# Third lent weight chunk behind the MoE work area, with attention statistics moved into the arena and the expert output sharing the gate buffer

A Trainium2 kernel in raw Bass, reviewed for correctness before it was run.

## The reference

~~~python
import math
import jax, jax.numpy as jnp
from jax import lax
import numpy as np
D_MODEL = 1024
BATCH = 1
SEQ = 256
DEPTH = 1
GRID_W = 64
MEM_LEN = 256
MEM_HEADS = 4
MEM_HEAD_DIM = 128
HEAD_DIM = 64
NA_HEADS = 8
NA_WIN_ROWS = 8
NA_WIN_COLS = 16
DIL_GROUPS = ((128, 1), (512, 4), (2048, 16))
DIL_HEADS_PER_GROUP = 4
DIL_HEADS = DIL_HEADS_PER_GROUP * len(DIL_GROUPS)
DIL_BLOCK = 128
T5_BUCKETS = 32
T5_MAX_DIST = 1024
N_EXPERTS = 32
TOP_K = 4
D_FF = D_MODEL
SWIGLU_ALPHA = 1.702
SWIGLU_LIMIT = 7.0
MOE_BLOCK = 128
RMS_EPS = 1e-6
NEG_INF = -1e30
N_BRANCH = 3
WIDTH_A = NA_HEADS * HEAD_DIM
WIDTH_B = DIL_HEADS * HEAD_DIM
WIDTH_B_OUT = DIL_HEADS_PER_GROUP * HEAD_DIM
WIDTH_C = MEM_HEADS * MEM_HEAD_DIM
IN_COLS = 3 * WIDTH_A + 3 * WIDTH_B + WIDTH_C + N_BRANCH * D_MODEL
kernel_name = "hybrid_gated_na_dilated_mem_moe_encoder"
def rms_norm(x, g):
    xf = x.astype(jnp.float32)
    y = xf * lax.rsqrt(jnp.mean(xf * xf, axis=-1, keepdims=True) + RMS_EPS)
    return (y * g.astype(jnp.float32)).astype(x.dtype)
def neighbourhood_attention(q, k, v, rpb):
    B, S, H, dh = q.shape
    rows = S // GRID_W
    wr = min(NA_WIN_ROWS, rows)
    wc = NA_WIN_COLS
    qg = q.reshape(B, rows, GRID_W, H, dh)
    kg = k.reshape(B, rows, GRID_W, H, dh)
    vg = v.reshape(B, rows, GRID_W, H, dh)
    col = jnp.arange(GRID_W)
    col_start = jnp.clip(col - wc // 2, 0, GRID_W - wc)
    col_idx = col_start[:, None] + jnp.arange(wc)[None, :]
    dc = col_idx - col[:, None]
    scale = dh ** -0.5
    def one_row(r):
        rs = jnp.clip(r - wr // 2, 0, rows - wr)
        k_rows = lax.dynamic_slice_in_dim(kg, rs, wr, axis=1)
        v_rows = lax.dynamic_slice_in_dim(vg, rs, wr, axis=1)
        k_win = k_rows[:, :, col_idx]
        v_win = v_rows[:, :, col_idx]
        q_r = lax.dynamic_index_in_dim(qg, r, axis=1, keepdims=False)
        s = jnp.einsum('bqhd,bnqchd->bhqnc', q_r, k_win).astype(jnp.float32) * scale
        dr = rs + jnp.arange(wr) - r
        bias = rpb[:, dr[None, :, None] + NA_WIN_ROWS - 1, dc[:, None, :] + NA_WIN_COLS - 1]
        s = s + bias[None].astype(jnp.float32)
        p = jax.nn.softmax(s.reshape(B, H, GRID_W, wr * wc), axis=-1)
        p = p.reshape(B, H, GRID_W, wr, wc).astype(v.dtype)
        return jnp.einsum('bhqnc,bnqchd->bqhd', p, v_win)
    out = lax.map(one_row, jnp.arange(rows))
    return out.transpose(1, 0, 2, 3, 4).reshape(B, S, H * dh)
def t5_bucket(rel):
    half = T5_BUCKETS // 2
    max_exact = half // 2
    ret = jnp.where(rel > 0, half, 0)
    n = jnp.abs(rel)
    nf = jnp.maximum(n, 1).astype(jnp.float32)
    large = max_exact + (jnp.log(nf / max_exact) / math.log(T5_MAX_DIST / max_exact)
                         * (half - max_exact)).astype(jnp.int32)
    large = jnp.minimum(large, half - 1)
    return ret + jnp.where(n < max_exact, n, large)
def dilated_group_attention(q, k, v, t5_bias, window, dil):
    B, S, H, dh = q.shape
    half = (window // 2) // dil
    L = S // dil
    def split(t):
        return t.reshape(B, L, dil, H, dh).transpose(0, 2, 1, 3, 4)
    qs, ks, vs = split(q), split(k), split(v)
    nb = -(-L // DIL_BLOCK)
    Lp = nb * DIL_BLOCK
    nk = DIL_BLOCK + 2 * half
    qs = jnp.pad(qs, ((0, 0), (0, 0), (0, Lp - L), (0, 0), (0, 0)))
    kp = jnp.pad(ks, ((0, 0), (0, 0), (half, Lp - L + half), (0, 0), (0, 0)))
    vp = jnp.pad(vs, ((0, 0), (0, 0), (half, Lp - L + half), (0, 0), (0, 0)))
    key_idx = jnp.arange(nb)[:, None] * DIL_BLOCK + jnp.arange(nk)[None, :]
    kb = kp[:, :, key_idx]
    vb = vp[:, :, key_idx]
    qb = qs.reshape(B, dil, nb, DIL_BLOCK, H, dh)
    s = jnp.einsum('brnqhd,brnkhd->brnhqk', qb, kb).astype(jnp.float32) * (dh ** -0.5)
    qi = jnp.arange(nb)[:, None] * DIL_BLOCK + jnp.arange(DIL_BLOCK)[None, :]
    ki = key_idx - half
    rel = ki[:, None, :] - qi[:, :, None]
    valid = (jnp.abs(rel) <= half) & (ki[:, None, :] >= 0) & (ki[:, None, :] < L)
    bias = t5_bias[t5_bucket(rel * dil)].astype(jnp.float32)
    s = s + bias.transpose(0, 3, 1, 2)[None, None]
    s = jnp.where(valid[None, None, :, None], s, NEG_INF)
    lse = jax.nn.logsumexp(s, axis=-1)
    p = jnp.exp(s - lse[..., None]).astype(v.dtype)
    o = jnp.einsum('brnhqk,brnkhd->brnqhd', p, vb)
    o = o.reshape(B, dil, Lp, H, dh)[:, :, :L].transpose(0, 2, 1, 3, 4).reshape(B, S, H, dh)
    lse = lse.transpose(0, 1, 2, 4, 3).reshape(B, dil, Lp, H)[:, :, :L]
    lse = lse.transpose(0, 2, 1, 3).reshape(B, S, H)
    return o, lse
def dilated_mixture(q, k, v, t5_bias):
    B, S, _, dh = q.shape
    G = DIL_HEADS_PER_GROUP
    outs, lses = [], []
    for gi, (window, dil) in enumerate(DIL_GROUPS):
        sl = slice(gi * G, (gi + 1) * G)
        o, l = dilated_group_attention(q[:, :, sl], k[:, :, sl], v[:, :, sl],
                                       t5_bias[:, sl], window, dil)
        outs.append(o)
        lses.append(l)
    w = jax.nn.softmax(jnp.stack(lses, axis=0), axis=0).astype(q.dtype)
    o = jnp.sum(w[..., None] * jnp.stack(outs, axis=0), axis=0)
    return o.reshape(B, S, G * dh)
def memory_attention(q, mk, mv):
    B, S, H, dh = q.shape
    s = jnp.einsum('bshd,bmhd->bhsm', q, mk).astype(jnp.float32) * (dh ** -0.5)
    p = jax.nn.softmax(s, axis=-1).astype(mv.dtype)
    return jnp.einsum('bhsm,bmhd->bshd', p, mv).reshape(B, S, H * dh)
def moe_ffn(h, router_w, router_b, w_gu, b_gu, w_dn, b_dn):
    N, D = h.shape
    logits = (h @ router_w).astype(jnp.float32) + router_b.astype(jnp.float32)
    top_val, top_idx = lax.top_k(logits, TOP_K)
    top_w = jax.nn.softmax(top_val, axis=-1)
    A = N * TOP_K
    e_flat = top_idx.reshape(-1)
    tok_flat = jnp.repeat(jnp.arange(N, dtype=jnp.int32), TOP_K)
    w_flat = top_w.reshape(-1)
    order = jnp.argsort(e_flat)
    e_sorted = e_flat[order]
    counts = jnp.bincount(e_flat, length=N_EXPERTS)
    starts = jnp.cumsum(counts) - counts
    padded = (counts + MOE_BLOCK - 1) // MOE_BLOCK * MOE_BLOCK
    pad_ends = jnp.cumsum(padded)
    pad_starts = pad_ends - padded
    dest = pad_starts[e_sorted] + (jnp.arange(A) - starts[e_sorted])
    n_slots = (-(-A // MOE_BLOCK)) * MOE_BLOCK + N_EXPERTS * MOE_BLOCK
    n_blocks = n_slots // MOE_BLOCK
    slot_tok = jnp.zeros((n_slots,), jnp.int32).at[dest].set(tok_flat[order])
    slot_w = jnp.zeros((n_slots,), h.dtype).at[dest].set(w_flat[order].astype(h.dtype))
    block_expert = jnp.minimum(
        jnp.searchsorted(pad_ends, jnp.arange(n_blocks) * MOE_BLOCK, side='right'), N_EXPERTS - 1)
    xs = h[slot_tok].reshape(n_blocks, MOE_BLOCK, D)
    def expert_block(args):
        xb, e = args
        gu = xb @ w_gu[e] + b_gu[e]
        g = jnp.minimum(gu[:, :D_FF], SWIGLU_LIMIT)
        u = jnp.clip(gu[:, D_FF:], -SWIGLU_LIMIT, SWIGLU_LIMIT)
        a = (u + 1.0) * (g * jax.nn.sigmoid(SWIGLU_ALPHA * g))
        return a @ w_dn[e] + b_dn[e]
    ys = lax.map(expert_block, (xs, block_expert)).reshape(n_slots, D)
    return jnp.zeros_like(h).at[slot_tok].add(ys * slot_w[:, None])
def setup_inputs(seed: int = 0) -> dict:
    key = jax.random.key(seed)
    ks = jax.random.split(key, 24)
    f32 = jnp.float32
    nrm = lambda k, shape, s: jax.random.normal(k, shape, f32) * s
    L = DEPTH
    return {
        "x": nrm(ks[0], (BATCH, SEQ, D_MODEL), 1.0),
        "mem": nrm(ks[1], (BATCH, MEM_LEN, D_MODEL), 1.0),
        "attn_norm_g": 1.0 + nrm(ks[2], (L, D_MODEL), 0.02),
        "mem_norm_g": 1.0 + nrm(ks[3], (L, D_MODEL), 0.02),
        "w_in": nrm(ks[4], (L, D_MODEL, IN_COLS), D_MODEL ** -0.5),
        "w_mem_kv": nrm(ks[5], (L, D_MODEL, 2 * WIDTH_C), D_MODEL ** -0.5),
        "na_rpb": nrm(ks[6], (L, NA_HEADS, 2 * NA_WIN_ROWS - 1, 2 * NA_WIN_COLS - 1), 0.2),
        "t5_rel_bias": nrm(ks[7], (T5_BUCKETS, DIL_HEADS), 0.2),
        "w_branch_a": nrm(ks[8], (L, WIDTH_A, D_MODEL), WIDTH_A ** -0.5),
        "w_branch_b": nrm(ks[9], (L, WIDTH_B_OUT, D_MODEL), WIDTH_B_OUT ** -0.5),
        "w_branch_c": nrm(ks[10], (L, WIDTH_C, D_MODEL), WIDTH_C ** -0.5),
        "w_out": nrm(ks[11], (L, D_MODEL, D_MODEL), D_MODEL ** -0.5),
        "ffn_norm_g": 1.0 + nrm(ks[12], (L, D_MODEL), 0.02),
        "router_w": nrm(ks[13], (L, D_MODEL, N_EXPERTS), D_MODEL ** -0.5),
        "router_b": nrm(ks[14], (L, N_EXPERTS), 0.01),
        "expert_w_gate_up": nrm(ks[15], (L, N_EXPERTS, D_MODEL, 2 * D_FF), D_MODEL ** -0.5),
        "expert_b_gate_up": nrm(ks[16], (L, N_EXPERTS, 2 * D_FF), 0.02),
        "expert_w_down": nrm(ks[17], (L, N_EXPERTS, D_FF, D_MODEL), D_FF ** -0.5),
        "expert_b_down": nrm(ks[18], (L, N_EXPERTS, D_MODEL), 0.02),
        "final_norm_g": 1.0 + nrm(ks[19], (D_MODEL,), 0.02),
    }
def reference(x, mem, attn_norm_g, mem_norm_g, w_in, w_mem_kv, na_rpb, t5_rel_bias,
              w_branch_a, w_branch_b, w_branch_c, w_out, ffn_norm_g, router_w, router_b,
              expert_w_gate_up, expert_b_gate_up, expert_w_down, expert_b_down, final_norm_g):
    B, S, D = x.shape
    M = mem.shape[1]
    split_points = list(np.cumsum([WIDTH_A, WIDTH_A, WIDTH_A, WIDTH_B, WIDTH_B, WIDTH_B, WIDTH_C])[:])
    for l in range(DEPTH):
        h = rms_norm(x, attn_norm_g[l])
        proj = h @ w_in[l]
        qa, ka, va, qb, kb, vb, qc, gate_logits = jnp.split(proj, split_points, axis=-1)
        qa = qa.reshape(B, S, NA_HEADS, HEAD_DIM)
        ka = ka.reshape(B, S, NA_HEADS, HEAD_DIM)
        va = va.reshape(B, S, NA_HEADS, HEAD_DIM)
        qb = qb.reshape(B, S, DIL_HEADS, HEAD_DIM)
        kb = kb.reshape(B, S, DIL_HEADS, HEAD_DIM)
        vb = vb.reshape(B, S, DIL_HEADS, HEAD_DIM)
        qc = qc.reshape(B, S, MEM_HEADS, MEM_HEAD_DIM)
        gates = jax.nn.sigmoid(gate_logits.astype(jnp.float32)).astype(x.dtype)
        gates = gates.reshape(B, S, N_BRANCH, D)
        m = rms_norm(mem, mem_norm_g[l])
        mk, mv = jnp.split(m @ w_mem_kv[l], 2, axis=-1)
        mk = mk.reshape(B, M, MEM_HEADS, MEM_HEAD_DIM)
        mv = mv.reshape(B, M, MEM_HEADS, MEM_HEAD_DIM)
        y_a = neighbourhood_attention(qa, ka, va, na_rpb[l]) @ w_branch_a[l]
        y_b = dilated_mixture(qb, kb, vb, t5_rel_bias) @ w_branch_b[l]
        y_c = memory_attention(qc, mk, mv) @ w_branch_c[l]
        merged = gates[:, :, 0] * y_a + gates[:, :, 1] * y_b + gates[:, :, 2] * y_c
        x = x + merged @ w_out[l]
        h = rms_norm(x, ffn_norm_g[l])
        y = moe_ffn(h.reshape(B * S, D), router_w[l], router_b[l], expert_w_gate_up[l],
                    expert_b_gate_up[l], expert_w_down[l], expert_b_down[l])
        x = x + y.reshape(B, S, D)
    return rms_norm(x, final_norm_g)
_drawn_inputs = setup_inputs
def setup_inputs(seed=0):
    import zlib
    import numpy as np
    out = dict(_drawn_inputs(seed))
    spreads = {}
    factors = {'mem_norm_g': 5.021,
     'expert_b_gate_up': 5.124,
     'expert_b_down': 5.932,
     'final_norm_g': 8.055,
     'na_rpb': 2.867,
     't5_rel_bias': 6.426,
     'router_b': 3.416}
    for name, (base, spread) in spreads.items():
        noise = np.random.default_rng([zlib.crc32(name.encode()), seed]).standard_normal(out[name].shape)
        drawn = base * np.exp(spread * noise) if base else spread * noise
        out[name] = __import__('jax').numpy.asarray(drawn.astype(out[name].dtype))
    for name, factor in factors.items():
        out[name] = (out[name] * factor).astype(out[name].dtype)
    return out
~~~

## The kernel before

This version passed the check below.

Parts that the change does not touch are left out, as marked.

~~~python
import math
from contextlib import ExitStack
import numpy as np
import concourse.bass as bass
from concourse import mybir
F32 = mybir.dt.float32
F32R = mybir.dt.float32r
I32 = mybir.dt.int32
ALU = mybir.AluOpType
ACT = mybir.ActivationFunctionType
AX_X = mybir.AxisListType.X
P = 128
D = 1024
KC = D // P
S = 256
T = S // P
MEM = 256
GRID_W, WIN_COLS, WIN_ROWS = 64, 16, 8
NA_HEADS, HD = 8, 64
DIL = (1, 4, 16)
DIL_WINDOW = (128, 512, 2048)
GROUP_HEADS = 4
DIL_HEADS = GROUP_HEADS * len(DIL)
MEM_HEADS, MEM_HD = 4, 128
T5_BUCKETS, T5_MAX_DIST = 32, 1024
EXPERTS, TOP_K = 32, 4
ALPHA, LIMIT, EPS = 1.702, 7.0, 1e-6
NEG = -1e30
SENTINEL = -3e38
REPLACED = -3.2e38
NO_SLOT = 4096.0
BLK = 64
CHUNK = 2048
RING = 20
FRONT_RING = 6
SPLIT_SLOT = 6
SCORE_SLOT = 8
SECOND_SPLIT_SLOT = 10
FRONT_SLOT = 12
FRONT_WORK = 22784
LATE_PARTS = (39, 41)
IMAGES = 3
EXPERT_CHUNKS = 12
MAX_OVERFLOW = S * TOP_K // BLK
REL = 2 * S
IMG = 2 * P + 2
SLOTS_W = 256
FRONT = ([("mem", i) for i in range(4)] + [("in", i) for i in (15, 16)] + [("in", i) for i in range(15)]
         + [("in", i) for i in range(17, 21)]
         + [("branch_a", 0), ("in", 25), ("in", 26), ("branch_a", 1), ("in", 27), ("branch_c", 0), ("in", 28),
            ("branch_c", 1), ("in", 21), ("branch_b", 0), ("in", 22), ("in", 23), ("in", 24)]
         + [("out", i) for i in range(4)])
NF = len(FRONT)
OUT0 = NF - 4
LAST_A, ONLY_B = FRONT.index(("branch_a", 1)), FRONT.index(("branch_b", 0))
WIDE = (("mem", 2), ("in", 4), ("in", 12), ("in", 17), ("in", 19), ("in", 25))
WIDE_FIRST = [i for i, chunk in enumerate(FRONT) if chunk in WIDE]
WIDE_LAST = [i + 1 for i in WIDE_FIRST]
assert all(FRONT[i + 1] == (FRONT[i][0], FRONT[i][1] + 1) for i in WIDE_FIRST)
PLAIN = [sum(not kind.startswith("branch") for kind, _ in FRONT[:i]) for i in range(NF + 1)]
MERGE_BANK = (6, 7, 2, 3)
UNITS = [("C", 0, 0), ("C", 1, 0)] + [("A", j, 0) for j in range(4)] + [("B", j, g) for j in range(2) for g in range(3)]
NU = len(UNITS)
OUTPUT_OF = [0, 1, 2, 3, 4, 5, 6, 6, 6, 7, 7, 7]
LAST_OF_B = (8, 11)
SCALE_AT = {2: 0, 3: 1, 4: 2, 5: 3, 6: 4, 7: 5, 8: 6, 11: 7}
TURN_LAG, PV_LAG = 3, 4
WARM = 18
STEP_AFTER = {6: 0, 7: 1, 10: 2, 11: 3, 12: 4, 13: 5, 18: 6, 19: 7, 20: 8, 22: 9, 23: 10, 24: 11, 27: 12, 28: 13, 29: 14,
              30: 15}
T5_STORE_AFTER = 11
STEP_SLOT = {s: i for i, s in STEP_AFTER.items()}
DOWN_BIAS_AT = {9: (0, 0), 10: (0, 1), 11: (1, 0), 12: (1, 1)}
IMAGE_AFTER = {u: 9 if u < 2 + IMAGES else STEP_SLOT[u - IMAGES] + FRONT_RING for u in range(2, NU)}
EARLY_AFTER = {36: 0, 38: 4, 39: 6, 40: 8, 41: 10}
FIRST_LAP = {2: 38, 12: 38, 14: 40, 18: 41, 16: NF}
FIRST_LONG = 4
LENT_TO = 5
LENT = (EXPERT_CHUNKS * LENT_TO + 2, EXPERT_CHUNKS * LENT_TO + 3)
QK_DONE, QKV_DONE = {"C": 6, "A": 10, "B": 18}, {"C": 6, "A": 12, "B": 21}
QKT = {0: 0, 1: 2, 2: 4, 3: 6, 6: 8, 7: 10, 8: 12, 9: 14, 10: 16, 11: 18, 15: 20, 16: 22}
V_COL = {4: 0, 5: 256, 12: 512, 13: 768, 14: 1024}
Q_SCALE = {0: HD ** -0.5, 1: HD ** -0.5, 6: HD ** -0.5, 7: HD ** -0.5, 8: HD ** -0.5,
           15: MEM_HD ** -0.5, 16: MEM_HD ** -0.5}
GATE_BRANCH = {**{i: (1, i - 17) for i in range(17, 21)}, **{i: (0, i - 25) for i in range(25, 29)},
               **{i: (1, i - 21) for i in range(21, 25)}}
def own_parity(u):
    kind, _, g = UNITS[u]
    return kind == "B" and g > 0
def image_rows(u):
    kind, j, g = UNITS[u]
# ... lines 92 to 98 left out
PART_PAIRS = ((0, 0), (1, 0), (0, 1))
def output_blocks(o):
    kind, j, _ = UNITS[last_unit_of(o)]
    return {"C": (20 + 2 * j, 2), "A": (j, 1), "B": (16 + j, 1)}[kind]
def gate_up_chunk(n):
    return EXPERT_CHUNKS * n - 4 if n else 0
def down_chunk(n):
    return gate_up_chunk(n + 1) + KC if n + 1 < EXPERTS else EXPERT_CHUNKS * EXPERTS - 4
def transfers():
    short, long, down = [(j, 2) for j in range(0, KC, 2)], [(0, 4), (4, 4)], [(KC, 2), (KC + 2, 2)]
    end_down = [(KC, 2), (KC + 2, 1), (KC + 3, 1)]
    order = [(0, *t) for t in short]
    for n in range(1, EXPERTS):
        lent = [(0, 4), (4, 2), (6, 1), (7, 1)]
        order += [(n, *t) for t in (lent if n == LENT_TO else long if FIRST_LONG <= n < EXPERTS - 1 else short)]
        order += [(n - 1, *t) for t in (down if n < EXPERTS - 1 else end_down)]
    order += [(EXPERTS - 1, *t) for t in end_down]
    c, out = 0, {}
    for e, j, m in order:
        out[c] = (e, j, m)
        c += m
    return out
TRANSFERS = transfers()
def last_unit_of(o):
    return max(u for u in range(NU) if OUTPUT_OF[u] == o)
def build(nc, t):
    w_in = t["w_in"].rearrange("l (k p) c -> (l p) k c", p=P)
    w_mem = t["w_mem_kv"].rearrange("l (k p) c -> (l p) k c", p=P)
    w_out = t["w_out"].rearrange("l (k p) c -> (l p) k c", p=P)
    w_br = {b: t[f"w_{b}"].rearrange("l (k p) c -> (l p) k c", p=P) for b in ("branch_a", "branch_b", "branch_c")}
    w_gu = t["expert_w_gate_up"].rearrange("l e (p a) c -> (l e) p (a c)", p=P)
    w_dn = t["expert_w_down"].rearrange("l e (k p a) c -> (l e) p k (a c)", p=P, a=4)
    b_gu = t["expert_b_gate_up"]
    na_rows = t["na_rows"]
    t5_scratch = nc.dram_tensor("t5_scratch", [DIL_HEADS, REL], F32, kind="Internal").ap()
    with ExitStack() as ctx:
        def sb(name, shape, dt=F32):
            return ctx.enter_context(nc.sbuf_tensor(name, shape, dt))
        def sem(name):
            return ctx.enter_context(nc.semaphore(name))
        ident = sb("ident", [P, P])
        g_rows = sb("g_rows", [4 * KC, P])
        g_cols = sb("g_cols", [P, 4 * KC])
        eps = sb("eps", [P, 1])
        x = sb("x_tokens", [P, T, D])
        xn = sb("x_normed", [P, T, D])
        hHL = sb("h_T_parts", [P, 2, KC, S], F32R)
        h_at = nc.sbuf_base - 2 * KC * S * 4
        until_ranked = sb("until_ranked", [P, 512])
        rw = until_ranked[:, 0:KC * EXPERTS].rearrange("p (k e) -> p k e", k=KC)
        earlier, ones = until_ranked[:, 256:256 + P], until_ranked[:, 256 + P:512]
        rb = sb("router_b_sb", [P, EXPERTS])
        stack4 = sb("stack4", [P, EXPERTS])
        pick_raw = sb("pick_raw", [P, 2, EXPERTS + 1])
        sumsq = sb("sumsq", [P, 4, T])
        rstd = sb("rstd", [P, 4, T])
        row_max = sb("row_max", [P, NU, 4])
        neg_max = sb("neg_max", [P, 8, 4])
        exp_sum = sb("exp_sum", [P, NU, 4])
        inv_sum = sb("inv_sum", [P, 8, 4])
        ovf = sb("ovf", [P, MAX_OVERFLOW + 1], I32)
        b_tmp = sb("b_tmp", [P, 2, 4])
        base = -(-nc.sbuf_base // 64) * 64
        FRONT0, MOE0 = FRONT_SLOT * CHUNK, RING * CHUNK
        arena = nc.alloc_sbuf_tensor_at("arena", [P, FRONT0 + FRONT_WORK], F32, offset=base)
        ring = arena[:, 0:RING * CHUNK].rearrange("p (r c) -> p r c", r=RING)
        def split_at(name, at, *dims):
            return nc.alloc_sbuf_tensor_at(name, [P, *dims], F32R, offset=base + 4 * at)
        def area(off, *dims):
            n = int(np.prod(dims))
            assert off + n <= FRONT0 + FRONT_WORK
            flat = arena[:, off:off + n]
            if len(dims) == 2:
                return flat.rearrange("p (a b) -> p a b", a=dims[0])
            if len(dims) == 3:
                return flat.rearrange("p (a b c) -> p a b c", a=dims[0], b=dims[1])
            if len(dims) == 4:
                return flat.rearrange("p (a b c d) -> p a b c d", a=dims[0], b=dims[1], c=dims[2])
            return flat
        pT = area(FRONT0, 2, 2, 2, S)
        image = area(FRONT0 + 2048, IMAGES, 2, IMG)
        na_mask = area(FRONT0 + 2048 + IMAGES * 2 * IMG, 4, GRID_W // 2)
        v = area(FRONT0 + 4352, T, 1280)
        mv = area(FRONT0 + 6912, T, MEM_HEADS * MEM_HD)
        qkT = area(FRONT0 + 8192, 24, S)
        mkT = area(FRONT0 + 14336, MEM_HEADS, MEM)
        scaled_ident = area(FRONT0 + 15360, 2, 4, P)
        gates = area(FRONT0 + 16384, T, D)
        onehot = area(FRONT0 + 4352, REL)[0:T5_BUCKETS + 3, :]
        t5_in = area(FRONT0 + 4864, DIL_HEADS)[0:T5_BUCKETS + 3, :]
        mem_raw = area(FRONT0, T, D)
        mem_n = area(FRONT0 + 16384, T, D)
        t5_rows = area(FRONT0 + 16384, REL)[0:DIL_HEADS, :]
        scores = ring[:, SCORE_SLOT:SCORE_SLOT + 2, :].rearrange("p a (b h t k) -> p (a b) h t k", b=2, h=2, t=2)
        w_parts = [split_at("w_parts", SPLIT_SLOT * CHUNK, 2, CHUNK), split_at("w_parts_odd", SECOND_SPLIT_SLOT * CHUNK, 2, CHUNK)]
        qkP = split_at("attention_parts", FRONT0 + 8192, 24, S)
        mkP = split_at("memory_parts", FRONT0 + 14336, MEM_HEADS, MEM)
        mergedHL = split_at("merged_T_parts", FRONT0 + 18688, 2, KC, S)
        mHL = split_at("mem_T_parts", FRONT0 + 8192, 2, KC, MEM)
        late_parts = nc.alloc_sbuf_tensor_at("late_parts", [P, 2, CHUNK], F32R, offset=h_at)
        def parts_at(i):
            return late_parts[:] if i in LATE_PARTS else w_parts[i % 2][:]
# ... lines 201 to 205 left out
        XT = nc.alloc_sbuf_tensor_at("gathered_T", [P, 2, KC, 2 * BLK], F32, offset=h_at)
        bias_raw = nc.alloc_sbuf_tensor_at("bias_raw", [P, 2, 512], F32, offset=h_at + 4 * 2 * KC * 2 * BLK)
        bias_parts = nc.alloc_sbuf_tensor_at("bias_parts", [P, 2, 512], F32R, offset=h_at + 4 * (2 * KC * 2 * BLK + 2 * 512))
        place = [MOE0]
        def moe(*dims):
            at = place[0]
            place[0] += int(np.prod(dims))
            return area(at, *dims)
        x1T = area(MOE0, KC, S)
        sq_tmp = xn[:, :, 0:SLOTS_W]
        P_pair, PW = moe(T, 2 * BLK), moe(T, 2 * BLK)
        WT = moe(2, S)
        ends_le = area(place[0], MAX_OVERFLOW, EXPERTS)
        gate_c, up_c = moe(512), moe(512)
        iota, part_sums = moe(BLK), moe(T, 4)
        assert place[0] <= FRONT0 + 18688
        router_parts = area(place[0], S)
        sig = moe(512)
        y_sb, aT = moe(512), moe(4, P)
        wT_sel = moe(S)[0:EXPERTS, :]
        pick = split_at("pick", place[0], 2, 2 * BLK)
        moe(2 * 2 * BLK)
        until_routed = area(place[0], 512)
        logits, top8, replaced = moe(T, 40), moe(T, 8), moe(T, 40)
        mask, neg_top = moe(T, EXPERTS), moe(T)
        prob, prob_m, w_sum, w_inv = moe(T, EXPERTS), moe(T, EXPERTS), moe(T), moe(T)
        tmp_a, tmp_b, count = moe(T, EXPERTS), moe(T, EXPERTS), moe(EXPERTS)
        w_sel, keys = moe(T, EXPERTS), moe(T, EXPERTS + 4)
        okeys = moe(T, EXPERTS)
        extra, ends = moe(EXPERTS), moe(EXPERTS)
        ovf_f = moe(MAX_OVERFLOW)
        final_g, far_iota, b_dn = x[:, 0, :], x[:, 1, :], x[0:EXPERTS, 1, :]
        final = xn[:]
        ps = ctx.enter_context(nc.psum_tensor("ps", [P, 8, 512], F32))
        landed = [sem(f"landed{i}") for i in range(RING)]
        lent_in = {c: sem(f"lent_in{c}") for c in LENT}
        sums_open = sem("sums_open")
        first_in, t5_in_done, consts_in = sem("first_in"), sem("t5_in_done"), sem("consts_in")
        mem_in = [sem(f"mem_in{i}") for i in range(T)]
        x_in = sem("x_in")
        t5_saved = sem("t5_saved")
        image_in = [sem(f"image_in{i}") for i in range(IMAGES)]
        iota_in, b_dn_in, final_g_in = sem("iota_in"), sem("b_dn_in"), sem("final_g_in")
        branch_evac = sem("branch_evac")
# ... lines 250 to 277 left out
        gate_ready, gu_drained, sig_ready = sem("gate_ready"), sem("gu_drained"), sem("sig_ready")
        prod_ready, act_ready = sem("prod_ready"), sem("act_ready")
        aT_ps, aT_ready, y_ready = sem("aT_ps"), sem("aT_ready"), sem("y_ready")
        sums_done = sem("sums_done")
        final_ready, half_squares, half_mean = sem("final_ready"), sem("half_squares"), sem("half_mean")
        dve_chain = sem("dve_chain")
        eps_ready = sem("eps_ready")
        block = ctx.enter_context(nc.Block())
        def front_landed(eng, i):
            eng.wait_ge(landed[i % FRONT_RING], 16 * (i // FRONT_RING + 1))
        def ring_slot(c):
            return (c + SCORE_SLOT) % RING
        def front_fills(r):
            return len(range(r, NF, FRONT_RING)) if r < FRONT_RING else 0
        x_flat = x[:].rearrange("p t c -> p (t c)")
        bias_flat = bias_raw[:].rearrange("p b c -> p (b c)")
        lent_pieces = {LENT[0]: [bias_flat[:, 0:512], bias_flat[:, 512:1024], until_ranked[:], until_routed],
                       LENT[1]: [x_flat[:, 512 * i:512 * (i + 1)] for i in range(4)]}
        def piece(c, i):
            return lent_pieces[c][i] if c in LENT else ring[:, ring_slot(c), 512 * i:512 * (i + 1)]
        def fills_through(c):
            return front_fills(ring_slot(c)) + sum(ring_slot(b) == ring_slot(c) for b in TRANSFERS if b <= c and b not in LENT)
        ALL_CHUNKS = EXPERTS * EXPERT_CHUNKS
        def overflow_fills(j):
            return front_fills(ring_slot(j)) + sum(ring_slot(c) == ring_slot(j) for c in TRANSFERS if c not in LENT) + 1
        def by_row(dst, tt):
            return dst[:, tt, :].rearrange("p (a q) -> p a q", a=KC)
        def rows_of(src, tt):
            return src[:, tt, :].rearrange("p (q a) -> p a q", a=KC)
        def bcast(ap, axis, n):
            dims = [list(d) for d in ap.ap]
            return bass.AP(ap.tensor, ap.offset, dims[:axis] + [[0, n]] + dims[axis:])
        def reversed_tiles(ap):
            dims = [list(d) for d in ap.ap]
            step, n = dims[-1]
            return bass.AP(ap.tensor, ap.offset + (P - 1) * step, dims[:-1] + [[P * step, n // P], [-step, P]])
        def output_parts(o):
            b, n = output_blocks(o)
# ... lines 316 to 322 left out
        def _(sp):
            def load_weights(e, j, m, r):
                if j < KC:
                    src = w_gu[bass.ds(e, 1), :, j * CHUNK:(j + m) * CHUNK].rearrange("o p c -> (o p) c")
                else:
                    first = (j - KC) % 2 * CHUNK
                    src = w_dn[bass.ds(e, 1), :, (j - KC) // 2, first:first + m * CHUNK].rearrange("o p c -> (o p) c")
                sp.dma_start(ring[:, r:r + m, :].rearrange("p r c -> p (r c)"), src).then_inc(landed[r], 16)
            for tt in range(T):
# ... lines 332 to 334 left out
            for i in range(NF):
# ... lines 336 to 344 left out
                if i in WIDE_FIRST or i in WIDE_LAST:
                    late = int(i in WIDE_LAST)
                    first = (n - late) * SLOTS_W
                    src = {"mem": w_mem, "in": w_in}[kind][:, 4 * late:4 * late + 4, first:first + 2 * SLOTS_W]
                    dst = dst.rearrange("p (k c) -> p k c", k=4)
                elif kind in ("mem", "in", "out"):
# ... lines 351 to 360 left out
                if i in EARLY_AFTER:
                    if i == 36:
                        sp.wait_ge(pv_done, NU)
                    if i == 38:
                        sp.wait_ge(branch_evac, 4)
                    if i == 40:
                        sp.wait_ge(chunk_used, ONLY_B + 1)
                    c = EARLY_AFTER[i]
                    load_weights(*TRANSFERS[c], ring_slot(c))
                if i == FRONT_RING - 1:
                    sp.dma_start(na_mask[:], t["na_mask"]).then_inc(consts_in, 16)
# ... lines 372 to 374 left out
                    sp.dma_start(rw, t["router_w"].rearrange("l (k p) e -> (l p) k e", p=P)).then_inc(consts_in, 16)
                    sp.dma_start(rb[:], bass.AP(t["router_b"].tensor, 0, [[0, P], [1, EXPERTS]])).then_inc(consts_in, 16)
                if i == T5_STORE_AFTER:
                    sp.wait_ge(t5_copied, 1)
                    sp.dma_start(t5_scratch, t5_rows).then_inc(t5_saved, 16)
                    sp.wait_ge(t5_saved, 16)
                for u in range(2, NU):
                    if i != IMAGE_AFTER[u]:
                        continue
                    if u - 2 >= IMAGES:
                        sp.wait_ge(scores_drained, u - IMAGES + 1)
                    row = image_rows(u)
                    rows, row = (na_rows, row) if row < NA_HEADS else (t5_scratch, row - NA_HEADS)
                    sp.dma_start(image[:, (u - 2) % IMAGES], bass.AP(rows.tensor, row * REL, [[2, P], [REL, 2], [1, IMG]])
                                 ).then_inc(image_in[(u - 2) % IMAGES], 16)
            def load_bias():
                for part in range(2):
                    for h in range(2):
                        row = EXPERTS * (2 * part + h)
                        sp.dma_start(bias_raw[row:row + EXPERTS], b_gu[0].rearrange("e (b h c) -> h e b c", b=2, h=2)[h]
                                     ).then_inc(bias_in, 16)
            sp.wait_ge(merged_ready, 4)
            sp.dma_start(iota, bass.AP(t["iota"].tensor, 0, [[0, P], [1, BLK]])).then_inc(iota_in, 16)
            for c, used in FIRST_LAP.items():
                sp.wait_ge(chunk_used, used)
                if used == NF:
                    load_bias()
                load_weights(*TRANSFERS[c], ring_slot(c))
            def lend(c, first, n, place):
                e, j, _ = TRANSFERS[c]
                src = w_gu[bass.ds(e, 1), :, j * CHUNK + 512 * first:j * CHUNK + 512 * (first + n)].rearrange("o p c -> (o p) c")
                sp.dma_start(place, src).then_inc(lent_in[c], 16)
            sp.wait_ge(normed, 3)
            sp.wait_ge(tile_normed, 1)
            sp.wait_ge(sums_open, 1)
            lend(LENT[1], 0, 4, x_flat)
            lend(LENT[0], 2, 1, until_ranked[:])
            sp.wait_ge(bias_ready, 1)
            lend(LENT[0], 0, 2, bias_flat)
            for c, (_, _, m) in TRANSFERS.items():
                if c < RING or c in LENT:
                    continue
                sp.wait_ge(chunk_used, NF + c - RING + m)
                load_weights(*TRANSFERS[c], ring_slot(c))
                if c == RING:
                    sp.wait_ge(routed, 1)
                    lend(LENT[0], 3, 1, until_routed)
                if c == gate_up_chunk(LENT_TO + 2):
                    assert c - RING + m > LENT[1]
                    sp.dma_start(b_dn, t["expert_b_down"].rearrange("l e c -> (l e) c")).then_inc(b_dn_in, 16)
                    sp.dma_start(final_g, bass.AP(t["final_norm_g"].tensor, 0, [[0, P], [1, D]])).then_inc(final_g_in, 16)
            sp.wait_ge(routed, 1)
            n_over = sp.value_load(ovf[0:1, MAX_OVERFLOW:MAX_OVERFLOW + 1], min_val=0, max_val=MAX_OVERFLOW)
            with sp.If(0 < n_over):
                sp.dma_start(far_iota, bass.AP(t["iota"].tensor, 0, [[0, P], [1, D]])).then_inc(iota_in, 16)
                with sp.Fori(0, MAX_OVERFLOW) as b:
                    with sp.If(b < n_over):
                        e_b = sp.value_load(ovf[0:1, bass.ds(b, 1)], min_val=0, max_val=EXPERTS - 1)
                        sp.wait_ge(chunk_used, b * EXPERT_CHUNKS + (NF + ALL_CHUNKS))
                        for j in range(0, EXPERT_CHUNKS, 2):
                            load_weights(e_b, j, 2, ring_slot(j))
            for tt in range(T):
# ... lines 437 to 440 left out
        def _(pool):
            for i in range(NF):
                if i:
                    front_landed(pool, i)
                for h in range(2):
                    half = slice(h * CHUNK // 2, (h + 1) * CHUNK // 2)
                    pool.wait_ge(high_ready, 2 * i + h + 1)
                    last = nc.gpsimd.tensor_tensor(parts_at(i)[:, 1, half], ring[:, i % FRONT_RING, half],
# ... lines 449 to 453 left out
        def _(pe):
# ... lines 455 to 616 left out
            for i, (kind, n) in enumerate(FRONT):
# ... lines 618 to 626 left out
                if kind.startswith("branch"):
                    pe.wait_ge(scores_drained, NU)
                    if i - PLAIN[i]:
                        pe.wait_ge(branch_evac, i - PLAIN[i])
# ... lines 631 to 696 left out
            open_with_x(1, 0).then_inc(sums_open, 1)
            def gather_half(half, width, bank=3):
                for k in range(4):
                    for tt in range(T):
# ... lines 701 to 703 left out
            def scatter(wt_slot, by_bank=None):
                for tt in range(T):
                    for hn in range(2):
                        if by_bank and tt + hn:
                            last.then_inc(by_bank, 1)
                        last = mm(ps[:, 4 + 2 * tt + hn, :], WT[64 * hn:64 * hn + 64, wt_slot, tt * P:(tt + 1) * P],
                                  y_sb[64 * hn:64 * hn + 64, :], False, False, skip_group_check=True)
                if by_bank:
                    last.then_inc(by_bank, 1)
            def bias_rows(pick_slot, first=True):
                for b in range(2):
                    mm(ps[:, b, :], pick[:, pick_slot, :], bias_parts[:, b, :], first, False, skip_group_check=True)
            def gate_up(weights, k, xt, first=False):
                for b in range(2):
                    for h in range(2):
                        last = mm(ps[64 * h:64 * h + 64, b, :], xt[:, k, :],
                                  weights(2 * b + h), first, k == KC - 1,
                                  skip_group_check=True)
                last.then_inc(chunk_used, 1)
# ... lines 723 to 726 left out
            def turn_act():
                for f in range(4):
                    last = nc.tensor.transpose(ps[:, 2, f * P:(f + 1) * P], sig.rearrange("p (q f) -> p f q", f=4)[:, f, :], ident[:])
                last.then_inc(aT_ps, 1)
            def down(slot, j, bank):
                for kk in range(2):
                    k = 2 * (j - KC) + kk
                    for hn in range(2):
                        last = mm(ps[64 * hn:64 * hn + 64, bank, :], aT[:, k % 4, BLK * (k // 4):BLK * (k // 4) + BLK],
                                  ring[:, slot, kk * D + 512 * hn:kk * D + 512 * (hn + 1)],
                                  k == 0, k == KC - 1)
# ... lines 738 to 741 left out
                                    ).then_inc(wT_ps if tt else WT_ps, 1)
            def add_down_bias(tt, hn):
                pe.wait_ge(b_dn_in, 16)
                mm(ps[:, 4 + 2 * tt + hn, :], wT_sel[:, tt * P:(tt + 1) * P], b_dn[:, 512 * hn:512 * (hn + 1)],
                   False, False, skip_group_check=True)
            pe.wait_ge(P_ready, 1)
            pe.wait_ge(normed, 3)
            pe.wait_ge(tile_normed, 1)
            gather_half(0, 2 * BLK)
            gather_half(1, 2 * BLK, 2)
            def weights_landed(c):
                if c in LENT:
                    pe.wait_ge(lent_in[c], {LENT[0]: 48, LENT[1]: 16}[c])
                else:
                    pe.wait_ge(landed[ring_slot(c)], 16 * fills_through(c))
            def down_products(n, bank):
                pe.wait_ge(aT_ready, n + 1)
                for j in range(KC, EXPERT_CHUNKS):
                    c = down_chunk(n) + j - KC
                    if c in TRANSFERS:
                        weights_landed(c)
                    down(ring_slot(c), j, bank)
            for n in range(EXPERTS):
                xt = XT[:, n // 2 % 2, :, BLK * (n % 2):BLK * (n % 2) + BLK]
                if n:
# ... lines 767 to 774 left out
                for k in range(KC):
                    c = gate_up_chunk(n) + k
                    if c in TRANSFERS:
                        weights_landed(c)
                    if n == 0 and k == 4:
                        pe.wait_ge(XT_ready, 2)
                    gate_up(lambda i: piece(c, i), k, xt, n == 0 and k == 0)
                    if k == 3:
# ... lines 783 to 789 left out
                        if n >= 2:
                            pe.wait_ge(y_ready, n - 1)
                            scatter((n - 2) % 2)
                        if n in DOWN_BIAS_AT:
                            add_down_bias(*DOWN_BIAS_AT[n])
                        if n >= 1:
                            pe.wait_ge(PW_ready, n)
# ... lines 797 to 854 left out
        def _(act):
            def square_sums(src, junk, m, arrive=None):
# ... lines 857 to 862 left out
                nc.scalar.activation(rstd[:, m, :], sumsq[:, m, :], ACT.Sqrt, scale=1.0 / D, bias=eps[:, 0:1]
                                     ).then_inc(std_ready, 1)
            def high_of_turned(parts, turn_no, gain, banks, first=0):
                for q, bank in enumerate(banks, first):
                    act.wait_ge(turned, 4 * turn_no + q + 1)
# ... lines 868 to 912 left out
            for i, (kind, n) in enumerate(FRONT):
# ... lines 914 to 956 left out
                if i in STEP_AFTER:
                    s = STEP_AFTER[i]
                    u = s - TURN_LAG
                    if 0 <= u < NU:
# ... lines 961 to 964 left out
                        nc.scalar.copy(pT[:, u % 2, 1, 0:k], ps[:, 7, 0:k * S].rearrange("p (k q) -> p k q", k=k)).then_inc(pT_act, 1)
                    if s < NU and s == last_unit_of(OUTPUT_OF[s]):
                        for w in range(NU):
                            if OUTPUT_OF[w] == OUTPUT_OF[s] and w not in LAST_OF_B:
                                exps(w)
                    u = s - PV_LAG
                    if 0 <= u < NU and u == last_unit_of(OUTPUT_OF[u]):
                        o = OUTPUT_OF[u]
                        act.wait_ge(pv_done, u + 1)
# ... lines 974 to 998 left out
            nc.scalar.copy(bias_parts[:], bias_raw[:]).then_inc(bias_high, 1)
            def move_gathered(half, xt, width, count_before, bank=3):
                act.wait_ge(gathered, count_before + 1)
                for k in range(4):
                    c = 4 * half + k
                    last = nc.scalar.mul(xt[:, c, 0:width], ps[:, bank, k * P:k * P + width],
                                         g_cols[:, 3 * KC + c:3 * KC + c + 1])
                last.then_inc(XT_ready, 1)
            for half in range(2):
                move_gathered(half, XT[:, 0], 2 * BLK, half, 3 - half)
            def move_weights(n, wt_slot):
                act.wait_ge(WT_ps, n + 2)
                nc.scalar.copy(WT[:, wt_slot, :], ps[:, 3, 0:S]).then_inc(WT_ready, 1)
            def sigmoid(n):
                act.wait_ge(gate_ready, n + 1)
                nc.scalar.activation(sig, gate_c, ACT.Sigmoid, scale=ALPHA).then_inc(sig_ready, 1)
            def move_down(chunks, bank):
                act.wait_ge(chunk_used, chunks + NF)
                nc.scalar.copy(y_sb, ps[:, bank, :]).then_inc(y_ready, 1)
            for n in range(EXPERTS):
                if n:
                    move_weights(n - 1, (n - 1) % 2)
                if n + 2 < EXPERTS:
                    move_gathered(n % 2, XT[:, (n // 2 + 1) % 2], 2 * BLK, n + 2)
                sigmoid(n)
                if n:
                    move_down(down_chunk(n - 1) + 4, 3)
            move_weights(EXPERTS - 1, (EXPERTS - 1) % 2)
            n_over = act.value_load(ovf[0:1, MAX_OVERFLOW:MAX_OVERFLOW + 1], min_val=0, max_val=MAX_OVERFLOW)
            with act.If(0 < n_over):
                with act.Fori(0, MAX_OVERFLOW) as b:
                    with act.If(b < n_over):
                        for half in range(2):
                            move_gathered(half, XT[:, 0], BLK, b * 2 + (EXPERTS + half))
                        move_weights(b + EXPERTS, 1)
                        sigmoid(b + EXPERTS)
                        move_down(b * EXPERT_CHUNKS + (ALL_CHUNKS + EXPERT_CHUNKS), 3)
            nc.scalar.activation(b_tmp[:, 0, 0:1], eps[:], ACT.Sqrt)
            for tt in range(T):
                for h in range(2):
                    cols = slice(512 * h, 512 * h + 512)
                    act.wait_ge(sums_done, 2 * tt + h + 1)
                    last = nc.scalar.activation(final[:, tt, cols], ps[:, 4 + 2 * tt + h, :], ACT.Square,
                                                accum_out=part_sums[:, tt, h:h + 1])
                    last.then_inc(half_squares, 1)
                act.wait_ge(half_squares, 2 * tt + 2)
                act.wait_ge(half_mean, tt + 1)
                nc.scalar.activation(rstd[:, 3, tt:tt + 1], part_sums[:, tt, 1:2], ACT.Sqrt, scale=1.0 / D,
                                     bias=sumsq[:, 3, tt:tt + 1]).then_inc(std_ready, 1)
        @block.vector
        def _(dve):
# ... lines 1050 to 1055 left out
            def normalise(src, dst, m):
# ... lines 1057 to 1060 left out
                last.then_inc(normed, 1)
            def low_of_turned(parts, turn_no, gain, banks, first=0):
                for q, bank in enumerate(banks, first):
                    dve.wait_ge(h_high, 4 * turn_no + q + 1)
                    high = parts[:, 0, 2 * q:2 * q + 2, :].bitcast(F32)
                    src = ps[:, bank, :].rearrange("p (k t) -> p k t", k=2)
                    if gain is None:
                        last = vec.tensor_tensor(parts[:, 1, 2 * q:2 * q + 2, :], src, high, ALU.subtract)
# ... lines 1069 to 1098 left out
            for i, (kind, n) in enumerate(FRONT):
# ... lines 1100 to 1128 left out
                if i in STEP_AFTER:
                    s = STEP_AFTER[i]
                    if s < NU:
# ... lines 1132 to 1161 left out
                        if s == last_unit_of(o):
                            top = row_max[:, s, :]
                            if kind_u == "B":
                                top = b_tmp[:, 0, :]
                                link(vec.tensor_reduce(top, row_max[:, s - 2:s + 1, :].rearrange("p u c -> p c u"), AX_X, ALU.max))
                            vec.tensor_scalar(neg_max[:, o, :], top, -1.0, None, ALU.mult).then_inc(max_ready, 1)
                    u = s - TURN_LAG
                    if 0 <= u < NU:
# ... lines 1170 to 1255 left out
            def pick_rows(pick_slot, e):
                vec.tensor_copy(pick[:, pick_slot, :].rearrange("p (h s) -> p h s", h=2),
                                bcast(pick_raw[:, :, e].rearrange("p h o -> p (h o)"), 2, BLK)).then_inc(pick_ready, 1)
            def expert(n, key_tile, slots, e, chunks, pick_next=None):
                dve.wait_ge(WT_ps, n + 1)
                for tt in range(T):
# ... lines 1262 to 1264 left out
                if pick_next is not None:
                    pick_rows(pick_next, slice(n + 1, n + 2))
                dve.wait_ge(chunk_used, chunks)
                vec.tensor_scalar(gate_c, ps[:, 0, :], LIMIT, None, ALU.min).then_inc(gate_ready, 1)
                vec.tensor_scalar(up_c, ps[:, 1, :], -LIMIT, LIMIT, ALU.max, ALU.min).then_inc(gu_drained, 1)
                dve.wait_ge(gate_ready, n + 1)
                dve.wait_ge(gu_drained, n + 2)
                vec.scalar_tensor_tensor(up_c, up_c, 1.0, gate_c, ALU.add, ALU.mult).then_inc(prod_ready, 1)
                dve.wait_ge(prod_ready, n + 1)
                dve.wait_ge(sig_ready, n + 1)
                vec.tensor_tensor(sig, up_c, sig, ALU.mult).then_inc(act_ready, 1)
                dve.wait_ge(aT_ps, n + 1)
                vec.tensor_copy(aT, ps[:, 2, :].rearrange("p (f s) -> p f s", f=4)).then_inc(aT_ready, 1)
            for n in range(EXPERTS):
                if n % 2 == 0 and n + 2 < EXPERTS:
# ... lines 1280 to 1284 left out
                expert(n, keys, iota[:, 0:BLK], slice(n, n + 1), NF + gate_up_chunk(n) + KC,
                       (n + 1) % 2 if n + 1 < EXPERTS else None)
            dve.wait_ge(chunk_used, ALL_CHUNKS + NF)
            vec.tensor_copy(y_sb, ps[:, 0, :]).then_inc(y_ready, 1)
            dve.wait_ge(routed, 1)
            n_over = dve.value_load(ovf[0:1, MAX_OVERFLOW:MAX_OVERFLOW + 1], min_val=0, max_val=MAX_OVERFLOW)
# ... lines 1291 to 1323 left out
def constants():
# ... lines 1325 to 1342 left out
    return {"pick": pick.reshape(P, 2, EXPERTS + 1), "bucket_onehot": onehot, "group_of_head": group, "na_mask": na_mask, "ident": np.eye(P, dtype=np.float32),
            "stack4": np.tile(np.eye(EXPERTS, dtype=np.float32), (4, 1)),
            "earlier": np.triu(np.ones((P, P), np.float32), 1), "iota": np.arange(D, dtype=np.float32)}
_DIRECT = ["x", "mem", "w_in", "w_mem_kv", "t5_rel_bias", "w_branch_a", "w_branch_b", "w_branch_c", "w_out", "router_w",
           "router_b", "expert_w_gate_up", "expert_b_gate_up", "expert_w_down", "expert_b_down", "final_norm_g"]
def kernel(**inputs):
# ... lines 1349 to 1362 left out
    t = {n: nc.dram_tensor(f"in_{n}", a.shape, mybir.dt.from_np(a.dtype), kind="ExternalInput").ap()
         for n, a in arrays.items()}
    t["out"] = nc.dram_tensor("out_0", (1, S, D), F32, kind="ExternalOutput").ap()
# ... lines 1366 to 1369 left out
~~~

## The change

The change prefetches one more expert weight chunk outside the ring. Three chunks of expert 6 (73, 74, 75) now land in memory whose front-phase use has ended, instead of two chunks of expert 5. Room for the third, `behind_work`, comes from moving the softmax statistics into an unused gap of the front area and letting `y_sb` share `gate_c`. A wait on `prod_ready` keeps the down-product copy from overwriting gate values still in use, and the down-bias additions move one expert later.

~~~diff
--- before.py
+++ after.py
@@ -36,9 +36,9 @@
 SPLIT_SLOT = 6
 SCORE_SLOT = 8
 SECOND_SPLIT_SLOT = 10
 FRONT_SLOT = 12
-FRONT_WORK = 22784
+FRONT_WORK = 23024
 LATE_PARTS = (39, 41)
 IMAGES = 3
 EXPERT_CHUNKS = 12
 MAX_OVERFLOW = S * TOP_K // BLK
@@ -69,15 +69,15 @@
 STEP_AFTER = {6: 0, 7: 1, 10: 2, 11: 3, 12: 4, 13: 5, 18: 6, 19: 7, 20: 8, 22: 9, 23: 10, 24: 11, 27: 12, 28: 13, 29: 14,
               30: 15}
 T5_STORE_AFTER = 11
 STEP_SLOT = {s: i for i, s in STEP_AFTER.items()}
-DOWN_BIAS_AT = {9: (0, 0), 10: (0, 1), 11: (1, 0), 12: (1, 1)}
+DOWN_BIAS_AT = {10: (0, 0), 11: (0, 1), 12: (1, 0), 13: (1, 1)}
 IMAGE_AFTER = {u: 9 if u < 2 + IMAGES else STEP_SLOT[u - IMAGES] + FRONT_RING for u in range(2, NU)}
 EARLY_AFTER = {36: 0, 38: 4, 39: 6, 40: 8, 41: 10}
 FIRST_LAP = {2: 38, 12: 38, 14: 40, 18: 41, 16: NF}
 FIRST_LONG = 4
-LENT_TO = 5
-LENT = (EXPERT_CHUNKS * LENT_TO + 2, EXPERT_CHUNKS * LENT_TO + 3)
+LENT_TO = 6
+LENT = tuple(EXPERT_CHUNKS * LENT_TO + j for j in (1, 2, 3))
 QK_DONE, QKV_DONE = {"C": 6, "A": 10, "B": 18}, {"C": 6, "A": 12, "B": 21}
 QKT = {0: 0, 1: 2, 2: 4, 3: 6, 6: 8, 7: 10, 8: 12, 9: 14, 10: 16, 11: 18, 15: 20, 16: 22}
 V_COL = {4: 0, 5: 256, 12: 512, 13: 768, 14: 1024}
 Q_SCALE = {0: HD ** -0.5, 1: HD ** -0.5, 6: HD ** -0.5, 7: HD ** -0.5, 8: HD ** -0.5,
@@ -108,9 +108,9 @@
     short, long, down = [(j, 2) for j in range(0, KC, 2)], [(0, 4), (4, 4)], [(KC, 2), (KC + 2, 2)]
     end_down = [(KC, 2), (KC + 2, 1), (KC + 3, 1)]
     order = [(0, *t) for t in short]
     for n in range(1, EXPERTS):
-        lent = [(0, 4), (4, 2), (6, 1), (7, 1)]
+        lent = [(0, 4), (4, 1), (5, 1), (6, 1), (7, 1)]
         order += [(n, *t) for t in (lent if n == LENT_TO else long if FIRST_LONG <= n < EXPERTS - 1 else short)]
         order += [(n - 1, *t) for t in (down if n < EXPERTS - 1 else end_down)]
     order += [(EXPERTS - 1, *t) for t in end_down]
     c, out = 0, {}
@@ -151,12 +151,8 @@
         stack4 = sb("stack4", [P, EXPERTS])
         pick_raw = sb("pick_raw", [P, 2, EXPERTS + 1])
         sumsq = sb("sumsq", [P, 4, T])
         rstd = sb("rstd", [P, 4, T])
-        row_max = sb("row_max", [P, NU, 4])
-        neg_max = sb("neg_max", [P, 8, 4])
-        exp_sum = sb("exp_sum", [P, NU, 4])
-        inv_sum = sb("inv_sum", [P, 8, 4])
         ovf = sb("ovf", [P, MAX_OVERFLOW + 1], I32)
         b_tmp = sb("b_tmp", [P, 2, 4])
         base = -(-nc.sbuf_base // 64) * 64
         FRONT0, MOE0 = FRONT_SLOT * CHUNK, RING * CHUNK
@@ -177,8 +173,11 @@
             return flat
         pT = area(FRONT0, 2, 2, 2, S)
         image = area(FRONT0 + 2048, IMAGES, 2, IMG)
         na_mask = area(FRONT0 + 2048 + IMAGES * 2 * IMG, 4, GRID_W // 2)
+        stats_at = FRONT0 + 4096
+        row_max, exp_sum = area(stats_at, NU, 4), area(stats_at + 64, NU, 4)
+        neg_max, inv_sum = area(stats_at + 128, 8, 4), area(stats_at + 192, 8, 4)
         v = area(FRONT0 + 4352, T, 1280)
         mv = area(FRONT0 + 6912, T, MEM_HEADS * MEM_HD)
         qkT = area(FRONT0 + 8192, 24, S)
         mkT = area(FRONT0 + 14336, MEM_HEADS, MEM)
@@ -220,9 +219,9 @@
         iota, part_sums = moe(BLK), moe(T, 4)
         assert place[0] <= FRONT0 + 18688
         router_parts = area(place[0], S)
         sig = moe(512)
-        y_sb, aT = moe(512), moe(4, P)
+        y_sb, aT = gate_c, moe(4, P)
         wT_sel = moe(S)[0:EXPERTS, :]
         pick = split_at("pick", place[0], 2, 2 * BLK)
         moe(2 * 2 * BLK)
         until_routed = area(place[0], 512)
@@ -233,8 +232,10 @@
         w_sel, keys = moe(T, EXPERTS), moe(T, EXPERTS + 4)
         okeys = moe(T, EXPERTS)
         extra, ends = moe(EXPERTS), moe(EXPERTS)
         ovf_f = moe(MAX_OVERFLOW)
+        behind_work = area(FRONT0 + FRONT_WORK - CHUNK, CHUNK)
+        assert place[0] <= FRONT0 + FRONT_WORK - CHUNK
         final_g, far_iota, b_dn = x[:, 0, :], x[:, 1, :], x[0:EXPERTS, 1, :]
         final = xn[:]
         ps = ctx.enter_context(nc.psum_tensor("ps", [P, 8, 512], F32))
         landed = [sem(f"landed{i}") for i in range(RING)]
@@ -290,9 +291,10 @@
         def front_fills(r):
             return len(range(r, NF, FRONT_RING)) if r < FRONT_RING else 0
         x_flat = x[:].rearrange("p t c -> p (t c)")
         bias_flat = bias_raw[:].rearrange("p b c -> p (b c)")
-        lent_pieces = {LENT[0]: [bias_flat[:, 0:512], bias_flat[:, 512:1024], until_ranked[:], until_routed],
+        lent_pieces = {LENT[2]: [behind_work[:, 512 * i:512 * (i + 1)] for i in range(4)],
+                       LENT[0]: [bias_flat[:, 0:512], bias_flat[:, 512:1024], until_ranked[:], until_routed],
                        LENT[1]: [x_flat[:, 512 * i:512 * (i + 1)] for i in range(4)]}
         def piece(c, i):
             return lent_pieces[c][i] if c in LENT else ring[:, ring_slot(c), 512 * i:512 * (i + 1)]
         def fills_through(c):
@@ -394,17 +396,18 @@
                         sp.dma_start(bias_raw[row:row + EXPERTS], b_gu[0].rearrange("e (b h c) -> h e b c", b=2, h=2)[h]
                                      ).then_inc(bias_in, 16)
             sp.wait_ge(merged_ready, 4)
             sp.dma_start(iota, bass.AP(t["iota"].tensor, 0, [[0, P], [1, BLK]])).then_inc(iota_in, 16)
+            def lend(c, first, n, place):
+                e, j, _ = TRANSFERS[c]
+                src = w_gu[bass.ds(e, 1), :, j * CHUNK + 512 * first:j * CHUNK + 512 * (first + n)].rearrange("o p c -> (o p) c")
+                sp.dma_start(place, src).then_inc(lent_in[c], 16)
             for c, used in FIRST_LAP.items():
                 sp.wait_ge(chunk_used, used)
                 if used == NF:
                     load_bias()
                 load_weights(*TRANSFERS[c], ring_slot(c))
-            def lend(c, first, n, place):
-                e, j, _ = TRANSFERS[c]
-                src = w_gu[bass.ds(e, 1), :, j * CHUNK + 512 * first:j * CHUNK + 512 * (first + n)].rearrange("o p c -> (o p) c")
-                sp.dma_start(place, src).then_inc(lent_in[c], 16)
+            lend(LENT[2], 0, 4, behind_work)
             sp.wait_ge(normed, 3)
             sp.wait_ge(tile_normed, 1)
             sp.wait_ge(sums_open, 1)
             lend(LENT[1], 0, 4, x_flat)
@@ -750,9 +753,9 @@
             gather_half(0, 2 * BLK)
             gather_half(1, 2 * BLK, 2)
             def weights_landed(c):
                 if c in LENT:
-                    pe.wait_ge(lent_in[c], {LENT[0]: 48, LENT[1]: 16}[c])
+                    pe.wait_ge(lent_in[c], {LENT[0]: 48, LENT[1]: 16, LENT[2]: 16}[c])
                 else:
                     pe.wait_ge(landed[ring_slot(c)], 16 * fills_through(c))
             def down_products(n, bank):
                 pe.wait_ge(aT_ready, n + 1)
@@ -1011,19 +1014,20 @@
                 nc.scalar.copy(WT[:, wt_slot, :], ps[:, 3, 0:S]).then_inc(WT_ready, 1)
             def sigmoid(n):
                 act.wait_ge(gate_ready, n + 1)
                 nc.scalar.activation(sig, gate_c, ACT.Sigmoid, scale=ALPHA).then_inc(sig_ready, 1)
-            def move_down(chunks, bank):
+            def move_down(chunks, bank, n):
                 act.wait_ge(chunk_used, chunks + NF)
+                act.wait_ge(prod_ready, n + 1)
                 nc.scalar.copy(y_sb, ps[:, bank, :]).then_inc(y_ready, 1)
             for n in range(EXPERTS):
                 if n:
                     move_weights(n - 1, (n - 1) % 2)
                 if n + 2 < EXPERTS:
                     move_gathered(n % 2, XT[:, (n // 2 + 1) % 2], 2 * BLK, n + 2)
                 sigmoid(n)
                 if n:
-                    move_down(down_chunk(n - 1) + 4, 3)
+                    move_down(down_chunk(n - 1) + 4, 3, n)
             move_weights(EXPERTS - 1, (EXPERTS - 1) % 2)
             n_over = act.value_load(ovf[0:1, MAX_OVERFLOW:MAX_OVERFLOW + 1], min_val=0, max_val=MAX_OVERFLOW)
             with act.If(0 < n_over):
                 with act.Fori(0, MAX_OVERFLOW) as b:
@@ -1031,9 +1035,9 @@
                         for half in range(2):
                             move_gathered(half, XT[:, 0], BLK, b * 2 + (EXPERTS + half))
                         move_weights(b + EXPERTS, 1)
                         sigmoid(b + EXPERTS)
-                        move_down(b * EXPERT_CHUNKS + (ALL_CHUNKS + EXPERT_CHUNKS), 3)
+                        move_down(b * EXPERT_CHUNKS + (ALL_CHUNKS + EXPERT_CHUNKS), 3, b + EXPERTS)
             nc.scalar.activation(b_tmp[:, 0, 0:1], eps[:], ACT.Sqrt)
             for tt in range(T):
                 for h in range(2):
                     cols = slice(512 * h, 512 * h + 512)
~~~

## The check

The check is the build for the chip, then a run in the instruction-level simulator with its race detector on. The run must end, and the outputs must be finite and agree with the reference within bounds. The ways it can end:

A. it passes
B. a data race: two accesses to the same memory (SBUF, PSUM or DRAM) that nothing orders, a PSUM bank conflict among them
C. a semaphore race: a wait that different increments can meet, or an increment or clear that is not ordered with a wait and can change what the wait sees
D. deadlock or hang: instructions wait on each other for ever, whether the build finds the cycle, the simulator stops, or the run times out
E. NaN or inf turns up in an output or on the way
F. wrong values: finite, but they differ from the reference by more than the check allows
G. a read of memory that was never written or still holds another tile's data, or an access out of bounds
H. the build refuses the kernel: no space, an operand or instruction that the hardware rules do not allow, or a check of the builder such as low-precision accumulation
I. the chip stops the program with an error

## The review, before the run

**`y_sb = gate_c` (highest risk).** DVE writes `gate_c` for expert n. ACT's `sigmoid(n)` and DVE's `scalar_tensor_tensor` read it. ACT's `move_down(..., n)` then writes y of expert n-1 there.
- DVE's read is closed by the new `act.wait_ge(prod_ready, n + 1)`.
- ACT's own sigmoid read precedes the copy only in ACT program order. This is a write after a read on one in-order engine, not the read-after-write case the Trainium skill's VectorE page warns of. It is the place that deserves the least trust.
- PE reads y(n-1) in `scatter` at k == 3 of expert n+1, after `y_ready` ≥ n. DVE's next `gate_c` write waits for `NF + gate_up_chunk(n+1) + KC`, which is incremented by k = 7, after that scatter. Safe.
- For expert 31, DVE writes `y_sb` itself after waiting on its own `prod_ready` and on `sig_ready`. The order against scatter(30) is the one the old single buffer already needed.
- `ends_le` and `x1T` also cover `gate_c`. Both appear to be routing temporaries finished before the expert loop; the routing code itself is not shown.

**Deadlock.** `prod_ready` n+1 needs gate_up(n), `gate_ready` and `gu_drained`. `move_down` already waited for down(n-1), which PE runs after gate_up(n), and for `gate_ready` through `sigmoid(n)`. Nothing on the product path waits for the y that this copy writes. The overflow trip passes `b + EXPERTS`, the same expression `sigmoid` uses.

**Statistics at FRONT0+4096.** The image ends at 3596 and the mask at 3724; `v` starts at 4352. The four pieces start at 4096, 4160, 4224 and 4288 and end at 4320, so nothing shown overlaps. This is ring slot 14, filled by chunk 6 at i == 39. SP has by then passed `pv_done` ≥ NU and `branch_evac` ≥ 4. The final scaling is at step 11; its turns and value products follow, the last at step 15. The statistics are therefore dead.

**`behind_work`.** MoE placement ends at FRONT0+20854 after `y_sb`'s 512 words go. `behind_work` spans 20976..23024, so the assertion holds. It covers part of `mergedHL` (18688..22784). `lend(LENT[2], ...)` follows the `FIRST_LAP` entry that waits `chunk_used` ≥ NF, after the last `out` product. The buffers that moved down 512 words were inside `mergedHL` before and still are.

**Chunk bookkeeping.** gate_up_chunk(6) = 68. The list (0,4),(4,1),(5,1),(6,1),(7,1) gives keys 68, 72, 73, 74, 75, and LENT is 73, 74, 75. Chunk 72 fills slot 0 after NF+53, when chunk 52 is used. Chunk 92 fills slots 0..3 after NF+76. No four-slot transfer wraps, because starts are multiples of 4. `fills_through` skips lent chunks, so the `landed` counts follow. `lent_in` expects 48, 16 and 16 for three, one and one DMAs, which matches.

**`b_dn` and `final_g`.** They load at c = 92 after `chunk_used` ≥ NF+76, so chunk 74 in `x_flat` is consumed. The assertion reads 76 > 74. The first bias use is now expert 10, well after the issue point, and `wT_sel` is not overwritten.

**PSUM bank 3.** `move_down` may run later, but the `y_ready` wait at k == 3 still precedes the scatter. No bank assignment changes.

**Space.** Statistics free 640 bytes and the arena grows by 960. With padding, the listed tensors and the arena end near 227.1 KB per partition. The Trainium skill's SBUF page gives 224 KiB (229,376 bytes) active. The earlier version already exceeded the usual 208 KiB, so the descriptor scratch must be reduced. Growth is about 320 bytes, tight but plausible.

**Shapes and numerics.** `area(..., NU, 4)` and `area(..., 8, 4)` keep the old shapes. `gate_c` and `y_sb` are both 512 words of F32. Arithmetic is unchanged.

Chances: A 0.81, B 0.07, C 0.01, D 0.02, E 0.01, F 0.02, G 0.02, H 0.03, I 0.01.

Forecast: A.

## The result

The version failed with a data race.

~~~text
RaceCondition: Single-core race (core 0)
WRITE(arena_49) without proper synchronization with prior op READ(arena_49) which is Activation instruction #247, but this WRITE is only synchronized with Activation instructions through #246.
Prior Instruction I-6231 : ACT Activation wait:S[gate_ready]>=2 out=[dt.float32@arena_49_set+43080:[[47600, 128], [1, 512]]] in=[dt.float32@arena_49_set+41984:[[47600, 128], [1, 512]], 0, 1.702, 0] func=ActivationFunctionType.Sigmoid  update:S[sig_ready]++1
Current Instruction I-6234 : ACT TensorCopy wait:S[prod_ready]>=2 out=[dt.float32@arena_49_set+41984:[[47600, 128], [1, 512]]] in=[dt.float32@ps_set+1536:[[4096, 128], [1, 512]]]  update:S[y_ready]++1
~~~

## The repair

A later version passed the same check. Against the failing version:

~~~diff
--- before.py
+++ after.py
@@ -1012,18 +1012,19 @@
             def move_weights(n, wt_slot):
                 act.wait_ge(WT_ps, n + 2)
                 nc.scalar.copy(WT[:, wt_slot, :], ps[:, 3, 0:S]).then_inc(WT_ready, 1)
             def sigmoid(n):
                 act.wait_ge(gate_ready, n + 1)
                 nc.scalar.activation(sig, gate_c, ACT.Sigmoid, scale=ALPHA).then_inc(sig_ready, 1)
             def move_down(chunks, bank, n):
                 act.wait_ge(chunk_used, chunks + NF)
                 act.wait_ge(prod_ready, n + 1)
+                act.wait_ge(sig_ready, n + 1)
                 nc.scalar.copy(y_sb, ps[:, bank, :]).then_inc(y_ready, 1)
             for n in range(EXPERTS):
                 if n:
                     move_weights(n - 1, (n - 1) % 2)
                 if n + 2 < EXPERTS:
                     move_gathered(n % 2, XT[:, (n // 2 + 1) % 2], 2 * BLK, n + 2)
                 sigmoid(n)
                 if n:
                     move_down(down_chunk(n - 1) + 4, 3, n)
~~~

## Why

**The fault.** The change makes two buffers one: `y_sb, aT = gate_c, moe(4, P)`. Two ACT instructions that used to touch different memory now touch the same 512 words.

- `sigmoid(n)` reads them: `nc.scalar.activation(sig, gate_c, ACT.Sigmoid, scale=ALPHA)`.
- `move_down(..., n)` then writes them: `nc.scalar.copy(y_sb, ps[:, bank, :])`.

The tool's addresses agree with the layout. `MOE0` is 20 × 2048 = 40960. `P_pair`, `PW` and `WT` take 256 + 256 + 512 words, so `gate_c` starts at 41984. The message gives 41984 as the Sigmoid's input and as the TensorCopy's output, both 512 words long.

**Which trip.** The Sigmoid waits for `gate_ready` ≥ 2, which is n + 1 with n = 1. The copy waits for `prod_ready` ≥ 2, again n = 1. That is the first trip in which `if n:` lets `move_down` run.

**Why the waits do not order the pair.** The copy has two waits, and neither depends on `sigmoid(1)` having finished.

- `act.wait_ge(prod_ready, n + 1)` is met by DVE's `scalar_tensor_tensor`, which needs `gate_ready` and `gu_drained`. DVE's `dve.wait_ge(sig_ready, n + 1)` comes after that instruction. So `prod_ready` covers DVE's read of `gate_c` and says nothing of ACT's read.
- `act.wait_ge(chunk_used, chunks + NF)` is met by the down products of expert n-1. PE starts those after `pe.wait_ge(aT_ready, n + 1)` inside `down_products(n-1)`. That chain goes back through `act_ready` work to the Sigmoid of expert n-1, not of expert n.

Only program order on ACT remains, and the detector does not count it. It reports the read as Activation instruction #247 and the write as ordered only through #246.

**The repair.** One line is added: `act.wait_ge(sig_ready, n + 1)`. `sigmoid(n)` itself increments `sig_ready` on completion, once per expert, so n + 1 is reached only when that read has ended. This adds a real completion order between read and write; it does not silence the check. It cannot deadlock, since `sigmoid(n)` stands earlier on the same engine and waits only for `gate_ready`. In the overflow trips the argument is `b + EXPERTS` for both functions, so the counts match there too.

The `prod_ready` wait stays necessary. `sig_ready` does not cover DVE's read of `gate_c` in `scalar_tensor_tensor`. Each wait covers one of the two readers.

The last expert needed no new line. DVE writes `y_sb` there itself, after its own `dve.wait_ge(sig_ready, n + 1)` in the preceding `expert` call.

**What has nothing to do with it.** The repair leaves these as they were, and the repaired version passes:
- the statistics at `stats_at`;
- `behind_work` and the third entry of `LENT`;
- the new `lent` transfer list;
- the shifted `DOWN_BIAS_AT`;
- the larger `FRONT_WORK`.

Giving `y_sb` its own 512 words again would also part the two accesses, but with the rest of the layout as it is the arena would have to grow (not run).

**Not settled.** The output does not show which earlier wait ordered the copy through #246. It shows only the first report, so it is not known which later trips would have been reported.

## On a chip

Nothing shown settles whether it does harm. The Trainium skill's PSUM page calls the ScalarE queue strict FIFO and its ScalarE page says back-to-back ACTIVATEs overlap by about 93 ns; the same-engine stale-data hazard that its VectorE page reports as measured is a read after a write, not a write after a read. Harm would need a write of the copy to reach an element of `gate_c` before the Sigmoid has read it, and no run shows that.

## The review in hindsight

The review found the exact pair and then let it go: "ACT's own sigmoid read precedes the copy only in ACT program order. This is a write after a read on one in-order engine, not the read-after-write case". It assumed that issue order on one engine is enough for the race detector. No line of code closes that suspicion. It called this the place that deserves the least trust, yet gave B only 0.07.

The kernel shows its own convention. ACT waits for its own increments in `act.wait_ge(half_squares, 2 * tt + 2)`, and DVE does so in `dve.wait_ge(gate_ready, n + 1)` and `dve.wait_ge(prod_ready, n + 1)`. Those guard reads after writes, but they show that issue order is not taken as completion.

The other step was to ask what `prod_ready` proves. In `expert`, `dve.wait_ge(sig_ready, n + 1)` comes after the instruction that increments `prod_ready`. So the new wait covers one reader of `gate_c` out of two. ACT already owned a semaphore for the other, `sig_ready`, and `move_down` did not wait on it.

The sections on deadlock, placement and chunk counts are not contradicted by the later passing run.

## What to carry to other kernels

When two buffers are merged into one, list every reader of the old contents and name, for each, the semaphore whose increment proves that this reader has finished. A reader on the same engine as the new writer belongs in the list, because this race detector refused a write after a read on ACT that rested on program order alone. A wait on a consumer's result covers that consumer's reads and whatever that consumer had itself waited for by then, so check where the other readers' increments stand relative to it.
